# A change to a kernel

A Trainium2 kernel in raw Bass. Each change is traced through the code before it is run; then its result is given, and at the end why.

## The inputs

From the reference program:

~~~python
D_MODEL = 2048
BATCH = 1
SEQ = 256
DEPTH = 1
CHUNK = 64
D_BRANCH = D_MODEL // 2
HEAD_DIM = 64
RWKV_HEADS = D_BRANCH // HEAD_DIM
ATTN_HEADS = D_BRANCH // HEAD_DIM
LORA_DECAY = 64
LORA_ICLR = 64
DECAY_SCALE = 0.606531
PAST_CHUNKS = 8
PAST = PAST_CHUNKS * CHUNK
BAND = (PAST_CHUNKS + 1) * CHUNK
REL_CLIP = 256
N_BRANCH = 2
NORM_EPS = 1e-6
GN_EPS = 64e-5
IN_SIZES = (D_BRANCH,) * 8 + (D_MODEL,) * 2
D_IN = sum(IN_SIZES)
_first_inputs = first_inputs
_narrow_inputs = first_inputs
N_HEADS = 16
HEAD_DIM_2 = 128
N_KV_HEADS = 4
KV_REP = N_HEADS // N_KV_HEADS
D_ATTN = N_HEADS * HEAD_DIM_2
D_KV = N_KV_HEADS * HEAD_DIM_2
IDX_HEADS = 8
IDX_DIM = 64
TOPK_MAX = 256
Q_BLOCK = 128
SGU_CHUNK = 128
SGU_GROUPS = 16
D_SGU = D_MODEL
SGU_GROUP_DIM = D_SGU // SGU_GROUPS
D_FF = 4 * D_MODEL
REL_BUCKETS = 32
REL_MAX_DIST = 128
EPS = 1e-6
N_BRANCHES = 2
_first_inputs_2 = second_inputs
_narrow_inputs_2 = second_inputs
MIX_WIDTH = D_MODEL
POOL_WIDTH = MIX_WIDTH // 2
def setup_inputs(seed=0):
    out = dict(first_inputs(seed))
    for name, value in second_inputs(seed + 1).items():
        if name != "x":
            out[name + "_2"] = value
    for name, value in third_inputs(seed + 2).items():
        if name != "x":
            out[name + "_3"] = value
    return out
def setup_inputs(seed=0):
    import zlib
    import numpy as np
    out = dict(_drawn_inputs(seed))
    spreads = {}
    factors = {'rel_bias_2': 8.0,
     'norm1_g_2': 8.0,
     'sgu_ln_g_2': 8.0,
     'sgu_ln_b_2': 8.0,
     'sgu_b_2': 8.0,
     'norm2_g_2': 5.285}
    for name, (base, spread) in spreads.items():
        noise = np.random.default_rng([zlib.crc32(name.encode()), seed]).standard_normal(out[name].shape)
        drawn = base * np.exp(spread * noise) if base else spread * noise
        out[name] = __import__('jax').numpy.asarray(drawn.astype(out[name].dtype))
    for name, factor in factors.items():
        out[name] = (out[name] * factor).astype(out[name].dtype)
    return out
~~~

## The kernel

This version passes the check below. Parts that the changes do not touch are left out, as marked.

~~~python
from contextlib import ExitStack
import math
import numpy as np
import concourse.bass as bass
from concourse import mybir
F32 = mybir.dt.float32
I32 = mybir.dt.int32
F32R = mybir.dt.float32r
ALU = mybir.AluOpType
ACT = mybir.ActivationFunctionType
AX = mybir.AxisListType.X
P = 128
TOK = 256
D = 2048
DB = 1024
DC = D // P
BC = DB // P
NB = 256
UNIT = 8
SLOT = 4
RING = 3
PARTS = 4
# ... lines 23 to 28 left out
HIGHN = 16384
# ... lines 30 to 118 left out
    def __init__(self, name, blocks, nk, source, wide=False):
        self.name, self.blocks, self.nk, self.source, self.wide = name, blocks, nk, source, wide
        self.chunks = SLOT // 2 if wide else SLOT
        self.slots = nk // self.chunks
# ... lines 123 to 129 left out
class Beside:
# ... lines 131 to 136 left out
    def run(self, place):
        for entry in self.live:
            t, g, tick, n, moved = entry
            while tick is not None and t.start + tick * t.pace + moved.get(n, 0) <= place + 1e-9:
                tick, n = next(g, None), n + 1
            entry[2:4] = tick, n
# ... lines 143 to 158 left out
    def wait(self, eng, step, i=0):
        eng.wait_ge(self.s, self.value(step, i))
def build_kernel(nc, I, out_dram):
    ctx = ExitStack()
    with ctx:
        def sb(name, shape, dt=F32):
            return ctx.enter_context(nc.sbuf_tensor(name, shape, dt))
        def sem(name):
            return ctx.enter_context(nc.semaphore(name))
# ... lines 168 to 171 left out
        w_parts = sb("w_parts", [P, PARTS, 2, SLOT, NB], F32R)
        x_parts = sb("x_parts", [P, DC, 2, TOK], F32R)
        with nc.sbuf_tensor("high", [P, HIGHN], F32) as high:
# ... lines 175 to 188 left out
        sp_ = ctx.enter_context(nc.psum_tensor("sidep", [P, 4, 512], F32))
        unit_loaded = [sem(f"unit_loaded_{k}") for k in range(RING)]
        high_split, low_split, slot_used = sem("high_split"), sem("low_split"), sem("slot_used")
# ... lines 192 to 194 left out
        x_high_split, x_split = sem("x_high_split"), sem("x_split")
# ... lines 196 to 198 left out
        xt = low[:, 0:4096].rearrange("p (c t) -> p c t", t=TOK)
        def area(mem, start, chunks, width=TOK):
# ... lines 201 to 225 left out
        S, order = {}, []
        def section(name, blocks, nk, source, wide=False):
# ... lines 228 to 262 left out
        where = [(s, b, n) for s in order for b in range(s.blocks) for n in range(s.slots)]
# ... lines 264 to 317 left out
        def par(name, c=0, n=1):
            return prm[:, rows[name] + c:rows[name] + c + n]
# ... lines 320 to 335 left out
        filled, made, turned, copied, masks_made = (sem(x) for x in ("filled", "made", "turned", "copied", "masks_made"))
        rows_squared = sem("rows_squared")
        xrow = high[:, 6144:10240].rearrange("p (t c) -> p t c", t=2)
        prow = high[:, 10240:10624].rearrange("p (t c) -> p t c", t=3)
        row_squares, pre_row = high[:, 0:2048], high[0:16, 2048:2176]
        sums = smalls[:, 80:84]
        root, part = smalls[:, 84:88], smalls[:, 88:92]
# ... lines 343 to 366 left out
        def start_pool(pool):
# ... lines 368 to 402 left out
            for q in range(2):
                half = slice(64 * q, 64 * q + 64)
                keep(mask_su[half, 0:64], -1, [[1, 64]], -1)
                keep(mask_su[half, 64:128], 0, [[1, 64]], -1)
                keep(eye2[half, :], 0, [[1, 64]], -1, ALU.is_equal)
                for l in range(6):
                    w = 1 << l
                    v4 = level[half, l, :].rearrange("p (b u w) -> p b u w", u=2, w=w)
# ... lines 411 to 421 left out
        def keep_busy(pe, bank, n):
            for _ in range(n):
                pe.matmul(sp_[:, bank, 384:512], ident[:, :], ident[:, :], start=True, stop=True, skip_group_check=True)
        def start_tensor(pe):
# ... lines 426 to 429 left out
            pe.transpose(sp_[:, 3, 0:16], pre_row, ident[0:16, 0:16]).then_inc(turned, 1)
            keep_busy(pe, 2, 2)
            for g in range(8):
# ... lines 433 to 436 left out
                if g >= 3:
                    pe.wait_ge(copied, g - 1)
                for c in range(2):
                    for t in range(2):
                        m = pe.transpose(sp_[:, g % 3, c * TOK + t * P:c * TOK + t * P + P],
                                         xrow[:, t, (2 * g + c) * P:(2 * g + c + 1) * P], ident[:, :])
                m.then_inc(turned, 1)
            yield 9
            pe.wait_ge(params_loaded, 16 * (len(row_list) - 1))
            for t in range(3):
                m = pe.transpose(sp_[:, 3, t * P:(t + 1) * P], prow[:, t, :], ident[:, :])
            m.then_inc(turned, 1)
            yield 13
            pe.wait_ge(copied, 9)
            spread(pe, 1, 2, 1).then_inc(n_spread, 1)
        def spread(pe, bank, columns, after):
            pe.wait_ge(n_rooted, after)
            for t in range(columns):
                m = pe.matmul(sp_[:, bank, t * P:(t + 1) * P], root[:, t:t + 1].to_broadcast([P, P]), ident[:, :],
                              start=True, stop=True, skip_group_check=True)
            return m
        def start_scalar(act):
            for g in range(8):
                yield max(0, g - 1)
                pair = sp_[:, g % 3, :].rearrange("p (c t) -> p c t", c=2)
# ... lines 462 to 470 stand in the diff
            for t in range(2):
                yield (8.34, 9.34)[t]
                for n in range(4):
                    act.wait_ge(x_loaded[n], 16)
                if t:
                    act.wait_ge(rows_squared, 1)
                act.activation(row_squares, xrow[:, t, :], ACT.Square, accum_out=sums[:, t:t + 1]).then_inc(rows_squared, 1)
        def start_vector(v):
            yield 0
            v.wait_ge(turned, 1)
            v.tensor_copy(prm[:, 0:16], sp_[:, 3, 0:16]).then_inc(copied, 1)
            for g in range(2):
                v.wait_ge(turned, g + 2)
                v.tensor_copy(xt[:, 2 * g:2 * g + 2, :],
                              sp_[:, g % 3, :].rearrange("p (c t) -> p c t", c=2)).then_inc(copied, 1)
                split_low_gained(v, g, "pre", g + 1)
                if g == 0:
                    split_low(v, 0)
            for g in range(2, 8):
                yield g - 1
                split_low_gained(v, g, "pre", g + 1)
            yield 9.34
            v.wait_ge(turned, 10)
            v.tensor_copy(prm[:, 16:368], sp_[:, 3, 16:368]).then_inc(copied, 1)
            v.wait_ge(copied, 10)
            v.tensor_scalar(half_bm, par("b_merge", 0, 32), 0.5, None, ALU.mult).then_inc(copied, 1)
            v.tensor_scalar(omka, par("k_a", 0, 8), -1.0, 1.0, ALU.mult, ALU.add).then_inc(copied, 1)
            v.tensor_tensor(gain_23, par("final2", 0, 16), par("mix3", 0, 16), ALU.mult).then_inc(copied, 1)
            v.memset(raw_pad[:, :, :, 0:1], 0.0).then_inc(copied, 1)
# ... lines 500 to 505 left out
            v.wait_ge(n_spread, 1)
            v.tensor_copy(rstd[:, :], sp_[:, 1, 0:TOK]).then_inc(n_copied, 1)
            v.wait_ge(n_copied, 1)
        n_summed, n_meaned, n_rooted, n_spread, n_copied = (
            sem(x) for x in ("n_summed", "n_meaned", "n_rooted", "n_spread", "n_copied"))
        counts = {"summed": 0, "meaned": 1, "rooted": 1, "spread": 1, "copied": 1, "xs": 8}
        def gains(name, c):
            return gain_23[:, c:c + 1] if name == "gain_23" else par(name, c)
        def split_low_gained(v, g, gain, high):
            v.wait_ge(x_high_split, high)
            for c in range(2 * g, 2 * g + 2):
                m = v.scalar_tensor_tensor(x_parts[:, c, 1, :], xt[:, c, :], gains(gain, c),
                                           x_parts[:, c, 0, :].bitcast(F32), ALU.mult, ALU.subtract)
            m.then_inc(x_split, 1)
        class Rms:
            def __init__(self, name, blocks, chunks, mem, base, dst, sets=1, own=False, folded=False):
                self.blocks, self.chunks, self.dst, self.sets, self.folded = blocks, chunks, dst, sets, folded
                self.n = blocks * chunks * P
                w = chunks * TOK
                self.acc = [mem[:, base + k * w:base + (k + 1) * w] for k in range(sets)]
                self.own = own
# ... lines 527 to 530 left out
                self.summed, self.meaned, self.rooted, self.spread, self.copied = (
                    counts[x] + 1 for x in ("summed", "meaned", "rooted", "spread", "copied"))
# ... lines 533 to 535 left out
                if dst is not None:
                    counts["spread"] += 1
                if dst:
                    counts["copied"] += 1
            def square(self, act, b, src, gain=None):
# ... lines 541 to 543 left out
                m = act.activation(to[0].rearrange("p (c t) -> p c t", t=TOK), src, ACT.Square)
                if self.sets == 2:
                    for c in range(self.chunks):
                        m = act.activation(to[1][:, c * TOK:(c + 1) * TOK], src[:, c, :], ACT.Square, scale=gain(c))
                m.then_inc(self.squared, 1)
            def add(self, pool, b):
# ... lines 550 to 556 left out
                if self.folded and b == self.blocks - 1:
# ... lines 558 to 562 left out
                    if self.chunks == 2:
# ... lines 564 to 571 left out
            def folded_sums(self, pe):
                pe.wait_ge(self.added, self.blocks - 1 + self.chunks // 2)
                for k in range(self.sets):
                    for t in range(2):
                        m = pe.matmul(sp_[:, 0, 2 * k + t:2 * k + t + 1], self.acc[k][:, t * P:t * P + P], ones[:, 0:1],
                                      start=(k == 0 and t == 0), stop=(k == self.sets - 1 and t == 1), skip_group_check=True)
                m.then_inc(n_summed, 1)
            def tensor_sums(self, pe):
                if self.blocks > 2:
                    pe.wait_ge(self.added, self.blocks - 2)
                for part in (self.acc, self.sq[-1]):
                    if part is not self.acc or self.blocks < 3:
                        pe.wait_ge(self.squared, self.blocks)
                    for k in range(self.sets):
                        for t in range(2):
                            for c in range(self.chunks):
                                first = part is self.acc and k == 0 and t == 0 and c == 0
                                m = pe.matmul(sp_[:, 0, 2 * k + t:2 * k + t + 1], part[k][:, c * TOK + t * P:c * TOK + t * P + P],
                                              ones[:, 0:1], start=first, stop=(part is not self.acc and c == self.chunks - 1),
                                              skip_group_check=True)
# ... lines 592 to 594 left out
            def vector_mean(self, v):
                v.wait_ge(n_summed, self.summed)
                v.tensor_scalar(sums[:, 0:2], sp_[:, 0, 0:2], 1.0 / self.n, EPS, ALU.mult, ALU.add).then_inc(n_meaned, 1)
                if self.sets == 2:
                    v.wait_ge(n_meaned, self.meaned)
                    sum_chain.did(v, v.tensor_scalar(part[:, 0:2], sums[:, 0:2], EPS, None, ALU.mult))
                    v.scalar_tensor_tensor(sums[:, 2:4], sp_[:, 0, 2:4], 1.0 / self.n, part[:, 0:2], ALU.mult, ALU.add).then_inc(n_meaned, 1)
# ... lines 602 to 604 left out
            def vector_copy(self, v):
                v.wait_ge(n_spread, self.spread)
                for k in range(self.sets):
                    m = v.tensor_copy(self.dst[k][:, 0:TOK], sp_[:, 1, k * TOK:(k + 1) * TOK])
                m.then_inc(n_copied, 1)
                v.wait_ge(n_copied, self.copied)
# ... lines 611 to 631 left out
        class Split:
            def __init__(self, src, c0, ready, free, scale=1.0, to=x_parts):
                self.src, self.c0, self.ready, self.free, self.scale, self.to = src, c0, ready, free, scale, to
                self.n = src.shape[1]
                self.xs0 = counts["xs"]
                counts["xs"] += self.n // 4
            def scalar(self, act):
                for g in range(self.n // 4):
# ... lines 640 to 642 left out
                    self.ready(act, g)
                    act.activation(self.to[:, self.c0 + 4 * g:self.c0 + 4 * g + 4, 0, :], self.src[:, 4 * g:4 * g + 4, :],
                                   ACT.Copy, scale=self.scale).then_inc(x_high_split, 1)
            def vector(self, v):
                for g in range(self.n // 4):
                    yield g
                    c = self.c0 + 4 * g
                    v.wait_ge(x_high_split, self.xs0 + g + 1)
                    v.scalar_tensor_tensor(self.to[:, c:c + 4, 1, :], self.src[:, 4 * g:4 * g + 4, :], self.scale,
                                           self.to[:, c:c + 4, 0, :].bitcast(F32), ALU.mult, ALU.subtract).then_inc(x_split, 1)
# ... lines 653 to 658 left out
        lw = area(high, 12288, DC, P)
        hidden, before = high[:, 14336:14592], high[:, 14592:14849]
# ... lines 661 to 675 left out
        def lora_vector(v):
# ... lines 677 to 680 left out
            for m in range(2):
                yield 8 + m
                v.tensor_tensor(half_of(lw, m), half_of(lw, m), column("pre", 0), ALU.mult).then_inc(lora_mixed, 1)
# ... lines 684 to 694 left out
            v.tensor_tensor(hidden, sp_[:, 2, 0:TOK], rstd[:, :], ALU.mult).then_inc(lora_shifted, 1)
            v.tensor_tensor(before[:, 1:TOK + 1], sp_[:, 3, 0:TOK], rstd[:, :], ALU.mult).then_inc(lora_shifted, 1)
            v.wait_ge(lora_shifted, 2)
            v.tensor_tensor(hidden, hidden, before[:, 0:TOK], ALU.add).then_inc(lora_shifted, 1)
        def lora_tensor(pe):
            yield 17
            pe.wait_ge(lora_mixed, 6)
            pe.wait_ge(copied, 10)
# ... lines 703 to 719 left out
        def lora_scalar(act):
# ... lines 721 to 724 left out
            for g in range(4):
                yield 38 + 2 * g
                act.wait_ge(lora_projected, g + 1)
                for k in range(2):
                    act.activation(aT[:, 2 * g + k, :], sp_[:, 2 + g % 2, k * TOK:(k + 1) * TOK], ACT.Sigmoid,
                                   bias=par("a0", 2 * g + k)).then_inc(lora_activated, 1)
# ... lines 731 to 733 left out
        class Attention1:
# ... lines 735 to 761 left out
            def vector(self, v):
                dv, ac, pe_, sc, small = self.dv, self.ac, self.pe_, self.sc, self.small
                for i in range(4):
                    j, t0 = 2 * i + self.th, 12 * i
                    yield t0
                    if i == 0:
                        wait_scaled(v, "qk1", 7)
                        v.wait_ge(block_evacuated, S["v1"].block0 + 2)
# ... lines 770 to 793 left out
            def scalar(self, act):
                dv, ac, pe_, sc, small = self.dv, self.ac, self.pe_, self.sc, self.small
                for i in range(4):
# ... lines 797 to 804 left out
                    for hh in range(2):
                        yield t0 + 8 + hh
                        pe_.wait(act, f"turned{hh}", i)
# ... lines 808 to 1106 left out
        def rwkv_tensor(pe):
# ... lines 1108 to 1126 left out
            for i in range(4):
# ... lines 1128 to 1169 left out
                for g in range(2):
                    for c in range(4):
                        for n in range(2):
                            for rw in rwkv:
                                s, o = crossed(rw, n)
                                src = rw.b_t[s, c * 64:(c + 1) * 64] if g else v_[s, 2 * i + rw.th, c * 64:(c + 1) * 64]
# ... lines 1176 to 1438 left out
        def select_tensor(pe):
# ... lines 1440 to 1447 left out
            for pair in range(4):
                yield 2 + 2 * pair
                if pair >= 2:
                    pe.wait_ge(sel_weighed, 2 * pair - 2)
# ... lines 1452 to 1504 left out
        class Attention2(Attention):
# ... lines 1506 to 1510 left out
            def ready(self, v, i):
                if i == 0:
                    wait_scaled(v, "qk2", 9)
                    v.wait_ge(block_evacuated, S["values2"].block0 + 1)
# ... lines 1515 to 1547 left out
        def gelu_v(act):
            for h in range(2):
                yield h
                act.wait_ge(block_evacuated, S["v2"].block0 + 2 * h + 2)
# ... lines 1552 to 1632 left out
        def mix_vector(v):
            for p in range(4):
# ... lines 1635 to 1640 left out
                for u in (2 * p, 2 * p + 1):
# ... lines 1642 to 1649 left out
                    v.tensor_tensor(gated, sp_[:, 1 + 2 * (u % 2), :], gated, ALU.mult).then_inc(sgu_out, 1)
# ... lines 1651 to 1712 left out
        def pool_vector(v):
# ... lines 1714 to 1723 left out
            for g, win in enumerate(WINDOWS):
                src = u3[:, 2 * g:2 * g + 2, :]
# ... lines 1726 to 1734 left out
                v.tensor_tensor(d3[:, 2 * g:2 * g + 2, :], w0, src, ALU.subtract).then_inc(diffed, 1)
# ... lines 1736 to 1755 left out
        def pool_scalar(act):
            for g in range(4):
                yield (5, 9, 14, 19)[g]
                act.wait_ge(pool_mixed, g + 1)
                for j in range(2):
                    act.activation(yp[:, 2 * g + j, :], sp_[:, g, j * TOK:(j + 1) * TOK], ACT.Copy,
                                   scale=par("pscale", 2 * g + j)).then_inc(pool_scaled, 1)
# ... lines 1763 to 1771 left out
        class Attention3(Attention):
# ... lines 1773 to 1777 left out
            def ready(self, v, i):
# ... lines 1779 to 1781 left out
                v.wait_ge(block_evacuated, S[f"v3_{i // 2}"].block0 + 1)
# ... lines 1783 to 1792 left out
        def ya_scalar(act):
            for h in range(8):
# ... lines 1795 to 1798 left out
                act.activation(ya_parts(h)[:, 0, :], in3[:, 8 + h, :], ACT.Copy, scale=par("aout", h)).then_inc(heads_high, 1)
# ... lines 1800 to 1811 left out
        first_half_summed, rows_added, rows_squared3, rows_gained = (
            sem(x) for x in ("first_half_summed", "rows_added", "rows_squared3", "rows_gained"))
# ... lines 1814 to 1819 left out
        def wide_sums(k, t):
            return gp[:, k % 2, t].rearrange("p h t -> p (h t)")
        def rows_block(name, b):
            return (4 if name == "down3_1" else 0) + b + 1
        def turn_tensor(pe):
            for b in range(8):
                yield 4 * b
                if b == 0:
                    pe.wait_ge(n_copied, next_norm["out3a"][0].copied)
# ... lines 1829 to 1835 left out
        def turn_scalar(act):
            for b in range(8):
                yield 4 * b + 1.34
                act.wait_ge(out_turned, b + 1)
                act.activation(rowsb[:, :, 256 * b:256 * b + 256], sp_[:, 1 + b % 3, :].rearrange("p (t c) -> p t c", t=2),
                               ACT.Copy).then_inc(out_copied, 1)
# ... lines 1842 to 1868 left out
        def finish_scalar(act, t):
            act.wait_ge(n_rooted, final_rooted + t)
            act.wait_ge(rows_gained, 6)
            for b in BY_ACT[t]:
                act.activation(rows_of(t, b), rows_of(t, b), ACT.Copy, scale=root[:, t:t + 1]).then_inc(scaled_by_act, 1)
# ... lines 1874 to 1908 left out
        o1 = area(low, 4096, DC)
# ... lines 1910 to 1922 left out
        def sums_scalar(act, s, b, phase):
# ... lines 1924 to 1936 left out
            if phase == 0:
# ... lines 1938 to 1940 left out
                act.activation(lo_half[:, k % 2], gp[:, k % 2, :, 1, :], ACT.Copy).then_inc(lo_copied, 1)
# ... lines 1942 to 1944 left out
            if phase == (3 if s.name in on_pool else 1):
                if s.name == "za":
                    act.activation(za1[:, 2 * b:2 * b + 2, :], za1[:, 2 * b:2 * b + 2, :], ACT.Silu).then_inc(activated, 1)
                elif s.name == "gates":
                    act.activation(st[:, 0, :], st[:, 0, :], ACT.Tanh, scale=0.5, bias=half_bm[:, 2 * b:2 * b + 1])
                    act.activation(st[:, 1, :], st[:, 1, :], ACT.Tanh, scale=0.5, bias=half_bm[:, 2 * b + 1:2 * b + 2]).then_inc(activated, 1)
                elif s.name == "zr":
                    act.activation(st, st, ACT.Silu).then_inc(activated, 1)
                elif s.name in ("ga2", "gb2"):
                    act.activation(st, st, ACT.Tanh, scale=0.5).then_inc(activated, 1)
                elif s.name.startswith("up"):
                    act.wait_ge(finished_up, up_count(s.name, b))
                    act.activation(ff_parts[:, 2 * b:2 * b + 2, 0, :], st, ACT.Copy).then_inc(ff_high_split, 1)
# ... lines 1958 to 1966 left out
            if s.name in next_norm and phase == split_phase(s):
                c = slice(2 * b, 2 * b + 2)
                norm, gain, _ = next_norm[s.name]
# ... lines 1970 to 1972 left out
                m.then_inc(x_high_split, 1)
                norm.square(act, b, xt[:, c, :], lambda i: par("final2", 2 * b + i))
        o_gained = sem("o_gained")
        def sums_pool(pool, s, b):
            if s.name in on_pool:
                if b == 0:
                    pool.wait_ge(n_copied, norm1.copied if s.name[-1] == "2" else 1)
# ... lines 1980 to 1998 left out
        def token_sums(v, s, b):
# ... lines 2000 to 2002 left out
            v.wait_ge(first_half_summed, wide_block(s.name, b))
# ... lines 2004 to 2007 left out
        def sums_vector(v, s, b, phase):
# ... lines 2009 to 2015 left out
            if s.wide:
                if phase == 0:
                    if s.name == "down3_0" and b == 0:
                        v.wait_ge(out_copied, 8)
                    if s.name == "down3_1":
                        v.wait_ge(rows_added, b + 1)
                        v.wait_ge(block_evacuated, S["down3_0"].block0 + b + 1)
                    v.wait_ge(first_half_summed, wide_block(s.name, b))
                    last = s.name == "down3_1" and b == 3
                    v.tensor_tensor(rows_of(0, b), wide_sums(k, 0), rows_of(0, b), ALU.add).then_inc(rows_added, 1)
# ... lines 2026 to 2028 left out
                    v.tensor_tensor(rows_of(1, b), wide_sums(k, 1), rows_of(1, b), ALU.add).then_inc(block_evacuated, 1)
# ... lines 2030 to 2032 left out
            if phase == 0:
                v.wait_ge(lo_copied, lows_before[k + 1])
                if s.name in copies:
                    if s.name == "u2" and b == 5:
                        v.wait_ge(sel_masked, 10)
                    if s.name == "out" and b == 0:
                        v.wait_ge(x_split, mer_split.xs0 + 4)
# ... lines 2040 to 2057 left out
            if phase == 1:
                if s.name == "rkv":
                    raw = raw_pad[:, k % 2]
                    dst = area(high, 8192 + 512 * b, 2)
                    v.tensor_tensor(dst, raw[:, :, 0:TOK], raw[:, :, 1:TOK + 1], ALU.subtract).then_inc(mixed, 1)
                    v.wait_ge(mixed, 3 * b + 1)
                    for c in range(2):
                        v.scalar_tensor_tensor(dst[:, c, :], dst[:, c, :], par("mu_rkv", 2 * b + c), raw[:, c, 1:TOK + 1],
                                               ALU.mult, ALU.add).then_inc(mixed, 1)
                elif s.name == "branch":
# ... lines 2068 to 2082 left out
                elif s.name in residuals:
# ... lines 2084 to 2087 left out
                    v.tensor_tensor(xt[:, c, :], xt[:, c, :], st, ALU.add).then_inc(finished, 1)
                elif s.name.startswith("up"):
                    v.scalar_tensor_tensor(st, st, 0.0, st, ALU.max, ALU.mult).then_inc(finished_up, 1)
            elif phase == (3 if s.name in on_pool else 2):
# ... lines 2092 to 2097 left out
                elif s.name == "ga2":
# ... lines 2099 to 2104 left out
                elif s.name == "gb2":
# ... lines 2106 to 2111 left out
                elif s.name.startswith("up"):
# ... lines 2113 to 2115 left out
            if s.name in next_norm and phase == split_phase(s):
                _, gain, xs0 = next_norm[s.name]
                split_low_gained(v, b, gain, xs0 + b + 1)
        def sums_sync(sp, s, b):
            if s.name == "gates":
                sp.wait_ge(activated, act_count("gates", b))
                sp.dma_start(gates_dram[:, 2 * b:2 * b + 2, :], stage[:, (s.block0 + b) % 2]).then_inc(gate_stored[b % 2], 16)
        at = lambda name, b=0.0: S[name].slot0 + b * S[name].slots
# ... lines 2124 to 2126 left out
        att1 = [Attention1(0, low, 7424), Attention1(1, high, 14336)]
        for th in range(2):
            att1[th].thread(at("rkv", 0.25), 0.85)
        pieces = [[(high, 2048, 6656)], [(high, 6656, 8192), (low, 7424, 9472), (high, 14336, 16384)]]
# ... lines 2131 to 2152 left out
        def gates_sync(sp):
# ... lines 2154 to 2156 left out
            sp.wait_ge(x_split, ya_split.xs0 + 2)
# ... lines 2158 to 2163 left out
                sp.dma_start(mg[:, c, :], gates_dram[:, c, :]).then_inc(first_gates_loaded if b < 4 else gates_loaded, 16)
        threads.append(Thread("gates_back", at("branch"), 1.0, sync=gates_sync))
        def mer_ready(act, g):
            act.wait_ge(finished, fin_count("branch", 4 * g + 3))
        mer_split = Split(mer, 16, mer_ready, (), 0.5, ff_parts).thread("merged", at("branch", 4) + 0.67, at("branch", 4) - at("branch"))
        post = Rms("post", 8, 2, low, 8192, [])
# ... lines 2170 to 2176 stand in the diff
            post.tensor_sums(pe)
            post.tensor_spread(pe)
        def post_vector(v):
            yield 0
            post.vector_mean(v)
            v.wait_ge(n_spread, post.spread)
# ... lines 2183 to 2189 stand in the diff
                for c in range(2 * g, 2 * g + 2):
# ... lines 2191 to 2197 stand in the diff
                if g < 7:
                    residual(g + 1)
                low_halves(g)
            for b in range(1, 4):
                yield 4.34 + b
# ... lines 2203 to 2206 left out
            yield 10.67
            token_sums(v, S["values2"], 0)
        def post_pool(pool):
            yield 0
            post.pool_root(pool)
# ... lines 2212 to 2219 stand in the diff
                    yield (0, 1.67, 3.67, 5.34)[g // 2]
                    norm1.square(act, g // 2, xt[:, 2 * g - 2:2 * g + 2, :])
        threads.append(Thread("post", at("values2"), 1.0, tensor=post_tensor, vector=post_vector, gpsimd=post_pool, scalar=post_scalar))
        norm1.thread("norm1", at("values2") + 9.34, (0, 0.34, 1.34, 1.67))
        threads.append(Thread("bias2", at("index2") + 2, 0.5, sync=bias2_sync, vector=bias2_vector))
# ... lines 2225 to 2238 left out
        def norm_after(name, gain, dst, sets=1):
            norm = Rms(gain, 8, 2, low, 4096, dst, sets, folded=True)
            next_norm[name] = (norm, gain, counts["xs"])
            counts["xs"] += 8
            return norm.thread(gain, S[name].end, (2.67, 2.67, 4.0, 4.0) if sets == 1 else (3.67, 4.0, 5.0, 5.34))
# ... lines 2244 to 2249 left out
        def final2_vector(v):
            for c in range(DC):
                yield c
                v.scalar_tensor_tensor(xt[:, c, :], xt[:, c, :], par("final2", c), variance[:, :], ALU.mult, ALU.mult).then_inc(x_normed, 1)
# ... lines 2254 to 2269 left out
        def halves_ready(name, n):
            if name in before_section:
                return next_norm[before_section[name]][2] + (n + 1 if S[name].wide else 2 * n + 2)
            return {"v1": n + 1, "values2": norm1_xs0 + n + 1, "out": mer_split.xs0 + n + 1,
                    "out2": merged2_split.xs0 + n + 1}.get(name)
        before_section = {"up2_0": "out2", "v3_0": "down2_1", "up3_0": "out3a"}
        def operand(s, b, c):
            if s.name in ("out", "out2"):
                return ff_parts[:, 16 + c]
            if s.name.startswith("down"):
                return ff_parts[:, c]
            if s.name == "branch":
                return x_parts[:, 8 * branch_block(b)[0] + c]
            if s.name == "out3p":
                return yp_parts[:, c]
            if s.name == "out3a":
                return ya_parts(c)
            return x_parts[:, c]
        loads_of_unit = []
        for u in range(n_slots // 2):
            s, b, n = where[2 * u]
            loads_of_unit.append((loads_of_unit[u - RING] if u >= RING else 0) + 16 * len(s.source(b, n // 2)))
        def load_unit(sp, u):
            s, b, n = where[2 * u]
            if u >= RING:
                sp.wait_ge(low_split, 2 * (u - RING) + 2)
            for src, c0, width in s.source(b, n // 2):
                to = ring[:, u % RING].rearrange("p (c x) n -> p c (x n)", x=2) if s.wide else ring[:, u % RING, :, c0:c0 + width]
                sp.dma_start(to, src).then_inc(unit_loaded[u % RING], 16)
        first_half_loaded = sem("first_half_loaded")
        def load_half(sp, half):
            (src, _, _), = S["v1"].source(0, 0)
            to = ring[:, 0].rearrange("p (c x) n -> p c (x n)", x=2)
            return sp.dma_start(to[:, 2 * half:2 * half + 2], src[:, 2 * half:2 * half + 2])
# ... lines 2304 to 2307 left out
        def split_high(act, q):
            if q >= n_slots:
                return
            s, b, n = where[q]
# ... lines 2312 to 2316 left out
            if q >= PARTS:
                act.wait_ge(slot_used, q - PARTS + 1)
            act.activation(w_parts[:, q % PARTS, 0], ring[:, u % RING, SLOT * (q % 2):SLOT * (q % 2) + SLOT, :], ACT.Copy).then_inc(high_split, 1)
        def split_low(v, q):
# ... lines 2321 to 2323 left out
            v.wait_ge(high_split, q + 1)
            v.tensor_tensor(w_parts[:, q % PARTS, 1], ring[:, u % RING, SLOT * (q % 2):SLOT * (q % 2) + SLOT, :],
                            w_parts[:, q % PARTS, 0].bitcast(F32), ALU.subtract).then_inc(low_split, 1)
        def ended(q):
            if 1 <= q <= n_slots:
                s, b, n = where[q - 1]
                if n == s.slots - 1:
                    return s, b
            return None
        calm = ('za', 'rkv', 'branch', 'out', 'out2', 'up2_0', 'down2_0', 'up2_1', 'down2_1', 'out3a', 'up3_0', 'up3_1')
# ... lines 2334 to 2343 stand in the diff
                for half in range(2):
                    pe.matmul(wide_sums(k, t), operand(s, b, s.chunks * n + c)[:, half, tokens], w[:, 0, c, :],
                              start=(n == 0 and c == 0 and half == 0), stop=False, skip_group_check=True)
            if side is not None:
                side.run(q + (0.34, 0.67)[t])
            pe.wait_ge(low_split, q + 1)
            for c in range(s.chunks):
                m = pe.matmul(wide_sums(k, t), operand(s, b, s.chunks * n + c)[:, 0, tokens], w[:, 1, c, :],
                              start=False, stop=(n == s.slots - 1 and c == s.chunks - 1), skip_group_check=True)
            return m
        with nc.Block() as block:
            @block.sync
            def _(sp):
                side = Beside(sp, "sync", threads)
                side.run(-1)
                side.run(-0.33)
                for q in range(n_slots + 1):
                    side.run(q)
# ... lines 2362 to 2365 left out
                    side.run(q + 0.67)
                side.run(n_slots + 9)
            @block.gpsimd
            def _(pool):
                side = Beside(pool, "gpsimd", threads)
                side.run(-1)
                for q in range(n_slots + 1):
                    if ended(q):
                        sums_pool(pool, *ended(q))
                    side.run(q)
                    side.run(q + 0.34)
                    side.run(q + 0.67)
                side.run(n_slots + 9)
            @block.tensor
            def _(pe):
                side = Beside(pe, "tensor", threads)
                side.run(-1)
                for q in range(n_slots):
                    s, b, n = where[q]
                    k = s.block0 + b
# ... lines 2386 to 2392 stand in the diff
                    if b == 0 and s.name == "out3a":
                        pe.wait_ge(heads_split, 4 * n + 4)
                    if b in (0, 2) and s.name == "branch":
                        pe.wait_ge(x_split, (ya_split, y_split)[b // 2].xs0 + n + 1)
                    if b == 0 and s.name.startswith("down"):
                        pe.wait_ge(ff_split, up_count("up" + s.name[4:], n if s.wide else 2 * n + 1))
                    if q >= n_slots - PARTS:
                        if q == n_slots - PARTS:
                            for t in range(2):
                                for last in range(q, n_slots):
                                    m = wide_products(pe, last, t, None)
                                    if t == 1:
                                        m.then_inc(slot_used, 1)
# ... lines 2406 to 2412 stand in the diff
                                m.then_inc(first_half_summed, 1)
                    else:
                        halves = 1 if s.name == "index2" and b == 2 else 2
                        tiles = [(c, j) for c in range(SLOT) for j in range(halves)]
                        turned_round = s.name in calm and n % 2 == 1
                        def high_product(c, j):
                            return pe.matmul(gp[:, k % 2, j, :, :], w_parts[:, q % PARTS, 0, c, j * P:(j + 1) * P],
                                             operand(s, b, SLOT * n + c), start=(n == 0 and c == 0), stop=False, skip_group_check=True)
                        def low_product(c, j):
                            return pe.matmul(gp[:, k % 2, j, 0, :], w_parts[:, q % PARTS, 1, c, j * P:(j + 1) * P],
                                             operand(s, b, SLOT * n + c)[:, 0, :], start=False,
                                             stop=(n == s.slots - 1 and c == SLOT - 1), skip_group_check=True)
                        pe.wait_ge(high_split, q + 1)
                        if turned_round:
                            pe.wait_ge(low_split, q + 1)
                            for c, j in tiles:
                                low_product(c, j)
                        for at_tile, (c, j) in enumerate(tiles):
                            if at_tile == len(tiles) // 2:
                                side.run(q + 0.34)
                            m = high_product(c, j)
                        side.run(q + 0.67)
                        if not turned_round:
                            pe.wait_ge(low_split, q + 1)
# ... lines 2437 to 2439 left out
                side.run(n_slots + 9)
            @block.scalar
            def _(act):
                side = Beside(act, "scalar", threads)
                side.run(-1)
                split_high(act, 1)
                for q in range(n_slots + 1):
# ... lines 2447 to 2451 left out
                    side.run(q)
# ... lines 2453 to 2455 left out
                    side.run(q + 0.34)
# ... lines 2457 to 2460 left out
                    side.run(q + 0.67)
                side.run(n_slots + 9)
            @block.vector
            def _(v):
                side = Beside(v, "vector", threads)
                side.run(-1)
                split_low(v, 1)
                for q in range(n_slots + 1):
# ... lines 2469 to 2473 left out
                    side.run(q)
# ... lines 2475 to 2477 left out
                    side.run(q + 0.34)
                    if ended(q) and not last_of_section(q):
                        sums_vector(v, *ended(q), 2)
                    side.run(q + 0.67)
                    if ended(q - 1) and not last_of_section(q - 1):
                        sums_vector(v, *ended(q - 1), 3)
                side.run(n_slots + 9)
# ... lines 2485 to 2495 left out
~~~

## The check

Each version is built for the chip and then run in the instruction-level simulator with its race detector on. The run must end, and the outputs must be finite and agree with the reference within bounds. A version can fail by a data race, a semaphore race, a deadlock, NaN or inf, wrong values, a read of memory that it has not written, or a refusal by the build. The simulator fills memory that was never written with NaN and refuses most reads of bytes that still belong to an earlier tile.

## Change 1, to the kernel above

~~~diff
--- before.py
+++ after.py
@@ -462,9 +462,13 @@
                 if g >= 2:
                     act.wait_ge(turned, g + 2)
                     act.activation(xt[:, 2 * g:2 * g + 2, :], pair, ACT.Copy).then_inc(copied, 1)
-                act.wait_ge(copied, g + 2)
+                if g < 2:
+                    act.wait_ge(copied, 1)
+                    act.wait_ge(turned, g + 2)
+                else:
+                    act.wait_ge(copied, g + 2)
                 for c in range(2 * g, 2 * g + 2):
-                    m = act.activation(x_parts[:, c, 0, :], xt[:, c, :], ACT.Copy, scale=par("pre", c))
+                    m = act.activation(x_parts[:, c, 0, :], pair[:, c - 2 * g] if g < 2 else xt[:, c, :], ACT.Copy, scale=par("pre", c))
                 m.then_inc(x_high_split, 1)
                 if g == 0:
                     split_high(act, 0)
@@ -2170,7 +2174,8 @@
         norm1_xs0 = counts["xs"]
         counts["xs"] += 8
         norm1 = Rms("norm1", 4, 4, high, 0, [rstd], own=True, folded=True)
-        post_scaled, post_stored = (sem(x) for x in ("post_scaled", "post_stored"))
+        post_scaled, post_stored, first_scaled, first_stored = (
+            sem(x) for x in ("post_scaled", "post_stored", "first_scaled", "first_stored"))
         two = lambda a, g: a[:, 2 * g:2 * g + 2, :]
         def post_tensor(pe):
             yield 0
@@ -2183,7 +2188,7 @@
             v.wait_ge(o_gained, 8)
             def residual(g):
                 v.tensor_tensor(two(o1, g), two(o1, g), over(sp_[:, 1], 2), ALU.mult).then_inc(post_scaled, 1)
-                v.wait_ge(post_scaled, g + 1)
+                v.wait_ge(post_scaled, g)
                 v.tensor_tensor(two(xt, g), two(xt, g), two(o1, g), ALU.add).then_inc(post_stored, 1)
             def low_halves(g):
                 v.wait_ge(x_high_split, norm1_xs0 + g + 1)
@@ -2191,7 +2196,10 @@
                     m = v.scalar_tensor_tensor(x_parts[:, c, 1, :], xt[:, c, :], par("norm1", c),
                                                x_parts[:, c, 0, :].bitcast(F32), ALU.mult, ALU.subtract)
                 m.then_inc(x_split, 1)
-            residual(0)
+            for c in range(2):
+                v.tensor_tensor(o1[:, c, :], o1[:, c, :], sp_[:, 1, 0:TOK], ALU.mult).then_inc(first_scaled, 1)
+                v.wait_ge(first_scaled, c + 1)
+                v.tensor_tensor(xt[:, c, :], xt[:, c, :], o1[:, c, :], ALU.add).then_inc(first_stored, 1)
             for g in range(8):
                 if g > 2:
                     yield g - 3 + 0.34
@@ -2212,8 +2220,11 @@
         def post_scalar(act):
             for g in range(8):
                 yield (0, 0, 0.34, 0.67, 1.34, 2.34, 3.34, 4.34)[g]
-                act.wait_ge(post_stored, g + 1)
+                if g:
+                    act.wait_ge(post_stored, g)
                 for c in (2 * g, 2 * g + 1):
+                    if g == 0:
+                        act.wait_ge(first_stored, c + 1)
                     m = act.activation(x_parts[:, c, 0, :], xt[:, c, :], ACT.Copy, scale=par("norm1", c))
                 m.then_inc(x_high_split, 1)
                 if g % 2:
@@ -2334,10 +2345,37 @@
         def last_of_section(q):
             unhurried = ("qk1", "za", "rkv", "gates", "index2", "qk2", "v2", "u2", "ga2", "u3", "qk3_0", "qk3_1")
             return q == n_slots or (where[q][0] is not where[q - 1][0] and where[q - 1][0].name not in unhurried)
+        def split_weights(q):
+            return w_parts[:, q % PARTS].rearrange("p h (c x) n -> p h c (x n)", x=2)
+        def first_wide_products(pe, q, side):
+            s, b, n = where[q]
+            k, w, ready = s.block0 + b, split_weights(q), halves_ready(s.name, n)
+            def product(t, c, half, part):
+                return pe.matmul(wide_sums(k, t), operand(s, b, s.chunks * n + c)[:, half, t * P:(t + 1) * P], w[:, part, c, :],
+                                 start=(n == 0 and c == 0 and half == 0 and part == 0),
+                                 stop=(n == s.slots - 1 and c == s.chunks - 1 and half == 1), skip_group_check=True)
+            pe.wait_ge(x_high_split, ready)
+            pe.wait_ge(high_split, q + 1)
+            for c in range(s.chunks):
+                for t in range(2):
+                    product(t, c, 0, 0)
+            side.run(q + 0.34)
+            pe.wait_ge(low_split, q + 1)
+            for t in range(2):
+                for c in range(s.chunks):
+                    product(t, c, 0, 1)
+            side.run(q + 0.67)
+            pe.wait_ge(x_split, ready)
+            for t in range(2):
+                for c in range(s.chunks):
+                    m = product(t, c, 1, 0)
+                if t == 0 and n == s.slots - 1:
+                    m.then_inc(first_half_summed, 1)
+            return m
         def wide_products(pe, q, t, side):
             s, b, n = where[q]
             k = s.block0 + b
-            w = w_parts[:, q % PARTS].rearrange("p h (c x) n -> p h c (x n)", x=2)
+            w = split_weights(q)
             tokens = slice(t * P, (t + 1) * P)
             pe.wait_ge(high_split, q + 1)
             for c in range(s.chunks):
@@ -2386,7 +2424,7 @@
                     side.run(q)
                     if n == 0 and k >= 2:
                         pe.wait_ge(block_evacuated, k - 1)
-                    if b == 0 and halves_ready(s.name, n) is not None:
+                    if b == 0 and halves_ready(s.name, n) is not None and not s.wide:
                         pe.wait_ge(x_split, halves_ready(s.name, n))
                     if b == 0 and s.name == "out3p":
                         pe.wait_ge(pool_split, 1)
@@ -2406,7 +2444,9 @@
                                 if t == 0:
                                     m.then_inc(first_half_summed, 1)
                         continue
-                    if s.wide:
+                    if s.wide and b == 0 and halves_ready(s.name, n) is not None:
+                        m = first_wide_products(pe, q, side)
+                    elif s.wide:
                         for t in range(2):
                             m = wide_products(pe, q, t, side)
                             if t == 0 and n == s.slots - 1:
~~~

### Trace

1. The diff, hunk by hunk.
- start_scalar: for g = 0 and 1 ScalarE waits `copied` 1 and `turned` g+2, and reads `pair` (PSUM `sp_` bank g % 3) instead of `xt`.
- Semaphores: `first_scaled` and `first_stored` are added.
- residual: the wait becomes `post_scaled` g.
- post_vector: residual(0) becomes a per-chunk loop on `o1`, `xt` and `sp_` bank 1.
- post_scalar: g = 0 waits on `first_stored`; later trips wait on `post_stored` g.
- `first_wide_products` and `split_weights` are added, over `gp`, `w_parts` and `x_parts`.
- The `x_split` wait in the tensor loop is skipped for wide sections.
- Block 0 of a wide section with `halves_ready` takes the new function.

2. Residual counts. The first trip now increments `first_scaled` to 1 and 2, so residual(1) makes `post_scaled` 1 and waits for 1. residual(7) makes 7 and waits for 7. `post_stored` likewise runs 1 to 7, and ScalarE trip g waits for g. Each printed wait meets exactly one increment, with VectorE the only printed producer. Left-out lines might also use these semaphores; the printed ones agree.

3. Can ScalarE or VectorE read `xt` chunk 0 or 1 too early? At g = 0, c = 0 ScalarE waits `first_stored` 1, and at c = 1 it waits 2; each increment follows the matching add. Inside the vector loop `v.wait_ge(first_scaled, c + 1)` stands between the write of `o1[:, c]` and its read. `low_halves(0)` waits on `x_high_split`, which follows both stores. The square at g = 1 reads chunks 0 to 3: `first_stored` 2 was waited earlier on the same queue, and `post_stored` 1 covers chunks 2 and 3. Closed. The operands are [128, 256] with one PSUM input each, which is legal.

4. `first_wide_products`, accumulation. `wide_sums(k, t)` takes `gp[:, k % 2, t]`, whose `rearrange("p h t -> p (h t)")` gives 2 × 256 = 512 fp32, one 2 KiB bank per t. At n = 0 the start flag is set at c = 0, half 0, part 0, once for t = 0 and once for t = 1. These are different banks, so neither clears the other's bits. The products are high×high, high×low and low×high, the same three as in `wide_products`. The start is issued first in each bank, and stop comes at half 1 on the last c, which is issued last. Closed.

5. Its waits. `x_high_split` reaching `ready` precedes any read of half 0. `x_split` reaching `ready` precedes any read of half 1. For v1, `chunks` is 2, so slot n needs chunks 2n and 2n+1, and ready is n+1, which matches one `x_high_split` and one `x_split` increment per g. `high_split` and `low_split` guard parts 0 and 1. `first_half_summed` sits on the last t = 0 product, after that bank's earlier products; the Trainium skill's PSUM page says matmuls land in issue order. The waits are no stronger than the old ones, and no new cycle shows.

6. Now the start: `act.activation(x_parts[:, c, 0, :], pair[:, c - 2 * g] ...)`. At g = 0 it reads bank 0 once `turned` is 2 and `copied` is 1. The parameter `pre` is safe, since the only intended first increment is the copy into `prm[:, 0:16]`. `pair` is [P, 2, 256], index 0 or 1, a legal PSUM read.

7. Who else uses bank 0 then? VectorE does `v.wait_ge(turned, g + 2)` and then copies `sp_[:, g % 3, :]` to `xt`. At g = 0 that is also bank 0 and also released at `turned` 2. Formerly ScalarE waited `copied` 2, which followed this copy, and read `xt` in SBUF. Now both engines can read bank 0 on all 128 partitions together. The Trainium skill's PSUM page states that a ScalarE read against a VectorE read of one bank and quadrant is a collision, reads included. No wait orders the two at g = 0. At g = 1, VectorE reaches its copy only after `split_low(v, 0)`, and ScalarE only after `split_high(act, 0)`; the copy of bank 1 is again not ordered with ScalarE's read.

8. Who next writes bank 0? TensorE at g = 3 writes `sp_[:, g % 3, ...]`, bank 0, after `pe.wait_ge(copied, g - 1)`, that is `copied` 2. The intended two increments are the parameter copy and the VectorE copy of g = 0. Does either follow ScalarE's reads of bank 0? Neither does: VectorE's g = 0 copy waits only on `turned` 2, and its wait on `x_high_split` 1 comes after that increment. So these two increments do not cover ScalarE's reads of bank 0 for `x_parts` chunks 0 and 1. ScalarE's completion is signalled by `x_high_split`, which the printed lines of that loop do not wait on, but `first_wide_products` does. Lines 433 to 436 of that loop are left out and unchanged.

9. Bank 1, the same question. At g = 4 TensorE waits `copied` 3. VectorE's third increment is its g = 1 copy, preceded by `x_high_split` 1, which covers ScalarE's g = 0 only. That count does not cover ScalarE's g = 1 reads of bank 1.

10. Does `copied` stay in order? ScalarE increments it at g = 2 after `turned` 4. Before the change ScalarE had already waited `copied` 2 and 3, so its increment was always the fourth. Now it has waited only for 1. Its g = 2 increment may arrive before VectorE's g = 1 copy, or even its g = 0 copy. The count alone then does not say which increments have met TensorE's waits for 2 and 3. That increment arrives later: ScalarE must first finish g = 0, the weight split and g = 1.

11. Weighing. The residual and wide-product edits hold together. The start edit removes the order between ScalarE and VectorE on banks 0 and 1. The unordered access to bank 0 is met first, in the opening transposes, and exists on every schedule. The `copied` count is the main rival. Wrong values are possible only as a consequence. The forecast is a data race on the `sp_` banks.

Verdict before the run: it fails with a data race (chance of passing: 8 in 100).

### Result

The version failed with a data race.

~~~text
PsumBankConflict: PSUM bank conflict (core 0): Activation READ(sidep) and the earlier DVE READ(sidep) both use PSUM bank 4, partitions 0-31, and nothing orders them: the earlier instruction is DVE instruction #2 and engine Activation is only synchronized with DVE instructions through #1.
Prior Instruction I-29461 : DVE TensorCopy wait:S[turned]>=2 out=[dt.float32@low_set:[[9472, 128], [1, 512]]] in=[dt.float32@sidep_set:[[2048, 128], [1, 512]]]  update:S[copied]++1
Current Instruction I-24438 : ACT Activation wait:S[turned]>=2 out=[dt.float32r@x_parts_set:[[8192, 128], [1, 256]]] in=[dt.float32@sidep_set:[[2048, 128], [1, 256]], 0, dt.float32@prm_set:[[368, 128], [1, 1]], 0] func=ActivationFunctionType.Copy 
~~~

## Trying a fix

Step 7 found this: PSUM bank 4 is `sp_` bank 0, read after `turned` 2 by DVE's copy (I-29461) and Activation's scaled copy (I-24438). VectorE's copy is made to follow `x_high_split`; ScalarE's g = 2 increment and VectorE's read of its `xt` get `copied` waits.

~~~diff
--- before.py
+++ after.py
@@ -462,4 +462,5 @@
                 if g >= 2:
                     act.wait_ge(turned, g + 2)
+                    act.wait_ge(copied, g + 1)
                     act.activation(xt[:, 2 * g:2 * g + 2, :], pair, ACT.Copy).then_inc(copied, 1)
                 if g < 2:
@@ -486,6 +487,8 @@
             for g in range(2):
                 v.wait_ge(turned, g + 2)
+                v.wait_ge(x_high_split, g + 1)
                 v.tensor_copy(xt[:, 2 * g:2 * g + 2, :],
                               sp_[:, g % 3, :].rearrange("p (c t) -> p c t", c=2)).then_inc(copied, 1)
+                v.wait_ge(copied, g + 2)
                 split_low_gained(v, g, "pre", g + 1)
                 if g == 0:
~~~

ScalarE reads each bank first; VectorE's copy follows, so `copied` 2 and 3 cover both readers for TensorE. VectorE also waits for its own `xt` write, which `x_high_split` no longer implies. ScalarE's fourth increment follows the third. No cycle appears: ScalarE's first two trips need only `copied` 1 and `turned`. Left-out users of `post_stored`, or a fault in the later hunks, remain the risk; passing is likely. Chance of passing: 84 in 100.

The patched version passed the check.

The pass confirms that the three waits together order the start's accesses; no hunk was tested alone, and the patched version was not run on a chip. The patch cures the fault and keeps ScalarE's direct PSUM reads. It gives up the overlap of each of VectorE's two copies with ScalarE's reads of the same bank, which was the fault; the copy of bank 0 may still overlap ScalarE's reads of bank 1. VectorE's wait on `turned` g+2 is now redundant, since `x_high_split` g+1 follows ScalarE's own wait for that count. ScalarE's second trip also comes after `split_high(act, 0)`, whose waits stand in part in left-out lines, so the claim about a cycle rested on those lines too; the pass shows no deadlock. The other order of the reads was possible as well, with ScalarE after VectorE's copies.

## Why change 1 failed

The rule is in both the message and the Trainium skill's PSUM page: two engines on one bank and quadrant at the same time collide, reads against reads included. In the passing kernel ScalarE, for g = 0 and 1, waited `copied` g+2, after VectorE's copy of the bank, and read `xt` in SBUF. On a chip overlapping reads raise an error and mostly return wrong data; the failing version was not run on one.

The trace in hindsight. Step 7 decided it.

One small slip: step 3 gives each operation one PSUM input, but the add in that loop reads only `xt` and `o1`, which are in SBUF; its conclusion stands.

Steps 8, 9 and 10 were not shown by the run, as the first conflict stopped the simulation. In the patched version `copied` 2 and 3 come after ScalarE's reads, and ScalarE's g = 2 increment comes after `copied` 3.

The trace passed over one more lost order. `x_high_split` g+1 used to imply that VectorE's own copy into `xt` was complete, because ScalarE had waited `copied` g+2. After the change it did not, and `split_low_gained` read `xt` with no wait on that copy. The patched version waits for it; no run showed this gap on its own.

To carry over. When a change makes a second engine read a PSUM bank directly, check that waits order it against the first engine's accesses to the same bank and quadrant, reads included, as well as against the next write there.
